# A change to a kernel

A Trainium2 kernel in raw Bass. Each change is traced through the code before it is run; then its result is given, and at the end why.

## The inputs

From the reference program:

~~~python
D_MODEL = 1024
BATCH = 1
SEQ = 1024
DEPTH = 1
CTX_LEN = 256
GRID_W = 64
D_MIX = D_MODEL
D_CONV = D_MIX // 2
D_RWKV = D_MIX - D_CONV
RWKV_HEAD = 64
RWKV_HEADS = D_RWKV // RWKV_HEAD
W_LORA = 64
A_LORA = 64
G_LORA = 128
N_DIR = 2
D_FF = ((8 * D_MODEL // 3 + 127) // 128) * 128
PROJ = 3 * D_CONV + 3 * D_RWKV + W_LORA + A_LORA + G_LORA
RMS_EPS = 1e-6
GN_EPS = 64e-5
DECAY_SCALE = math.exp(-0.5)
HEAD_DIM = 64
FOX_HEADS = 8
SB_HEADS = 4
POOL_GROUPS = 4
POOL_WINDOWS = (2, 4, 8, 16)
POOL_GROUP_DIM = 64
FOX_W = FOX_HEADS * HEAD_DIM
SB_W = SB_HEADS * HEAD_DIM
POOL_W = POOL_GROUPS * POOL_GROUP_DIM
D_MIX_2 = FOX_W + POOL_W + SB_W
Q_BLOCK = 128
EPS = 1e-6
NEG = -1e30
IN_SPLITS = (
    FOX_W, FOX_W, FOX_W, FOX_W,
    FOX_HEADS,
    POOL_W, POOL_W,
    SB_W, SB_W, SB_W, SB_W,
)
D_IN = sum(IN_SPLITS)
_drawn_inputs = setup_inputs
def setup_inputs(seed=0):
    out = dict(first_inputs(seed))
    for name, value in second_inputs(seed + 1).items():
        if name != "x":
            out[name + "_2"] = value
    return out
def setup_inputs(seed=0):
    import zlib
    import numpy as np
    out = dict(_drawn_inputs(seed))
    spreads = {}
    factors = {'ctx': 8.0,
     'c_ctx': 8.0,
     'ada_b': 3.484,
     'rw_w0': 2.736,
     'rw_w_up': 7.157,
     'rw_k_k': 8.0,
     'rw_k_a': 7.414,
     'rw_ln_g': 4.995,
     'rw_ln_b': 8.0,
     'ffn_conv_b': 8.0,
     'norm_g_2': 5.069,
     'q_norm_g_2': 8.0,
     'k_norm_g_2': 8.0,
     'pool_scale_2': 8.0}
    for name, (base, spread) in spreads.items():
        noise = np.random.default_rng([zlib.crc32(name.encode()), seed]).standard_normal(out[name].shape)
        drawn = base * np.exp(spread * noise) if base else spread * noise
        out[name] = __import__('jax').numpy.asarray(drawn.astype(out[name].dtype))
    for name, factor in factors.items():
        out[name] = (out[name] * factor).astype(out[name].dtype)
    return out
~~~

## The kernel

This version passes the check below. Parts that the changes do not touch are left out, as marked.

~~~python
import numpy as np
import concourse.bass as bass
import concourse.mybir as mybir
from contextlib import ExitStack
F32 = mybir.dt.float32
F32R = mybir.dt.float32r
BF16 = mybir.dt.bfloat16
ALU = mybir.AluOpType
ACT = mybir.ActivationFunctionType
P = 128
D = 1024
KD = D // P
SEQ, CTX = 1024, 256
TOK = CTX + SEQ
HEAD = 64
CH = 512
PAIRS = CH // P
NFF = 22
GRID_W = 64
GRID_H = SEQ // GRID_W
C = 64
# ... lines 22 to 26 left out
BANK = 512
# ... lines 28 to 71 left out
def projections(nc, d, t):
    NADA = 16 * P
    GADA = KD
    SLOTS_ADA = 3
# ... lines 76 to 93 left out
    TILES = [(("w", 0), None, 0), (("g", 0), None, 1), (("v", 0), None, 2), (("k", 0), ("w", 0), 0), (("r", 0), ("g", 0), 1)]
    slot = {name: s for name, _, s in TILES}
    for _n in range(1, PAIRS + 1):
# ... lines 97 to 102 left out
        for x in ("cc", "v", "cx", "k", "r", "cb") if _n < PAIRS else ("cc", "cx", "cb"):
            name = (x, _c if x[0] == "c" else _n)
            slot[name] = slot[_old[x]]
            TILES.append((name, _old[x], slot[name]))
    tile_no = {name: i for i, (name, _, _) in enumerate(TILES)}
    before = {name: old for name, old, _ in TILES}
# ... lines 109 to 116 left out
    with ExitStack() as st:
        sem = Sems(nc, st, "b_")
        sb = lambda n, s, dt=F32: st.enter_context(nc.sbuf_tensor("b_" + n, s, dt))
        raw = t["raw_in"]
        with nc.sbuf_tensor("b_ada_in", [P, SLOTS_ADA, NADA], F32) as ada_in:
            pass
# ... lines 123 to 151 left out
        pre = [[t["h_spare"][:, x, :, P * i:P * (i + 1)] for i in range(2)] for x in range(2)]
        block_bank = (ps[PS_HEADS], ps[PS_NORM])
        quarter = lambda h, b: slice(HEAD * h + HEAD // 2 * b, HEAD * h + HEAD // 2 * (b + 1))
# ... lines 155 to 161 left out
        def _(sp):
            def load_w(name):
                i = tile_no[name]
                sp.wait_ge(sem("lo"), i)
                sp.dma_start(raw, d["w1"][i]).then_inc(sem("raw"), 16)
# ... lines 167 to 242 left out
                sp.wait_ge(sem(f"ops_stored{j}"), 16 * (NJ // 2 * m + 1))
            for i in range(2):
                for x in range(2):
                    slot = 2 * i if x == 0 else SLOTS - 2 - 2 * i
                    sp.dma_start(pre[x][i], d["ops"][x, :, slot:slot + 2, :, C:3 * C].rearrange("p j q z -> p (j q) z")).then_inc(sem(f"pre{x}{i}"), 16)
            store_job(m, 2)
# ... lines 249 to 264 stand in the diff
            sp.wait_ge(sem("vt_stored"), 128 * PAIRS)
            sp.wait_ge(sem("bonus_stored"), 16 * PAIRS)
            sp.wait_ge(sem("conv_stored"), 16 * PAIRS)
        @block.tensor
        def _(pe):
            def sums(g):
# ... lines 271 to 291 left out
            def dense(x, n, g):
# ... lines 293 to 298 left out
                pe.wait_ge(sem("lo"), tile_no[(x, n)] + 1)
# ... lines 300 to 343 left out
            def scan_blocks(x, i):
                pe.wait_ge(sem(f"pre{x}{i}"), 16)
                pe.wait_ge(sem("bonus"), 2 * PAIRS)
                if i:
                    pe.wait_ge(sem(f"raw_blocks{x}"), i)
                still, moving = (1, 0) if x == 0 else (0, 1)
                src = pre[x][i].rearrange("p (j q) (a c) -> p j q a c", j=2, a=2)
# ... lines 351 to 424 left out
        def _(act):
            A = nc.scalar.activation
            def hi(x, n):
                i = tile_no[(x, n)]
                s = slot[(x, n)]
                act.wait_ge(sem("raw"), 16 * (i + 1))
# ... lines 431 to 438 left out
                A(weights(s)[0], raw, ACT.Copy).then_inc(sem("hi"), 1)
# ... lines 440 to 518 left out
            hi("w", 0)
# ... lines 520 to 524 left out
            hi("g", 0)
            inputs_hi(1)
            inputs_hi(2)
            hi("v", 0)
            mods = 0
            for x, g in (("w", 0), ("w", 1), ("g", 1), ("w", 2), ("g", 2)):
# ... lines 531 to 536 left out
                if (x, g) == ("w", 2):
                    hi("k", 0)
# ... lines 539 to 542 left out
            hi("r", 0)
            for x, g in V0_FIRST:
# ... lines 545 to 547 left out
                if (x, g) == ("k", 1):
                    hi("cc", 0)
# ... lines 550 to 559 left out
            hi("v", 1)
            for n in range(1, PAIRS):
# ... lines 562 to 566 left out
                hi("cx", c)
# ... lines 568 to 576 left out
                hi("k", n)
# ... lines 578 to 580 left out
                hi("r", n)
# ... lines 582 to 588 left out
                hi("cb", c)
# ... lines 590 to 593 left out
                hi("cc", c + 1)
                read("r", n, 2)
                hi(*(("v", n + 1) if n + 1 < PAIRS else ("cx", n)))
# ... lines 597 to 600 left out
            hi("cb", c)
# ... lines 602 to 605 left out
            tanhs(m, 4)
            powers(m, 4)
            tanhs(m, 5)
            read_cc(c, 2)
            powers(m, 5)
            for i in range(2):
# ... lines 612 to 617 stand in the diff
            def lo(x, n):
                s = slot[(x, n)]
                pool.wait_ge(sem("hi"), tile_no[(x, n)] + 1)
                TT(weights(s)[1], raw, weights(s)[0].bitcast(F32), ALU.subtract).then_inc(sem("lo"), 1)
            def sigmoids(m, j):
                s, n = j % 2, width(JOBS[j][0])
# ... lines 624 to 638 left out
            lo("w", 0)
            lo("g", 0)
            inputs_lo(1)
            inputs_lo(2)
            for x, n in (("v", 0), ("k", 0), ("r", 0), ("cc", 0)):
                lo(x, n)
# ... lines 645 to 647 left out
            lo("v", 1)
            for n in range(1, PAIRS):
# ... lines 650 to 652 left out
                lo("cx", c)
# ... lines 654 to 657 left out
                lo("k", n)
                parts(m, 5)
                lo("r", n)
# ... lines 661 to 663 left out
                lo("cb", c)
                lo("cc", c + 1)
                lo(*(("v", n + 1) if n + 1 < PAIRS else ("cx", n)))
            m = PAIRS - 1
            for j in range(2, NJ):
                sigmoids(m, j)
                parts(m, j)
                if j == 2:
                    lo("cb", m)
# ... lines 673 to 883 left out
def scan(nc, d, t):
    DIRS, HEADS = range(2), range(2)
    ROWS = [slice(HEAD * h, HEAD * h + HEAD) for h in HEADS]
    BATCH = 4
    NBATCH = STEPS // BATCH
    HB = C // 2
    R, KK, B, K = range(4)
    with ExitStack() as st:
# ... lines 892 to 897 stand in the diff
        bk = ring("bk", [P, PAIRS, 2, C], 2)
        y = sb("y", [P, PAIRS, SEQ])
        with ExitStack() as early:
            pre_ring = [[early.enter_context(nc.sbuf_tensor(f"c_pre{x}{i}", [P, 2, PAIRS, 2 * C], F32)) for i in range(2)] for x in DIRS]
        w1_raw = sb("w1_raw", [P, 2, KD // 2, P])
        w1_hi, w1_lo = sb("w1_hi", [P, 3, KD // 2, P], F32R), sb("w1_lo", [P, 3, KD // 2, P], F32R)
# ... lines 904 to 906 left out
        ud = ring("ud", [P, BATCH, PAIRS, C], 2)
        td = ring("td", [P, BATCH, PAIRS, C], 2)
        sc = ring("sc", [P, PAIRS, C], 2)
        yd, = zip(*ring("yd", [P, PAIRS, HB], 1))
        gg, = zip(*ring("gg", [P, PAIRS, C], 1))
        s1, = zip(*ring("s1", [P, PAIRS, C], 1))
        pre = [[slot[:].rearrange("p j q (a c) -> p a j q c", a=2) for slot in pre_ring[x]] for x in DIRS]
        raw, = zip(*ring("raw", [P, BATCH, PAIRS, C], 1))
        nb = sb("nb", [P, HB * (HB + 1)])
        ui = sb("ui", [P, HB * (HB + 1)])
        ti = sb("ti", [P, HB, HB])
        mul = sb("mul", [P, 2048])
        wi = sb("wi", [P, HB // 2 * HB // 2])
        bank = [[st.enter_context(nc.psum_tensor(f"c_ps{x}{n}", [P, BANK], F32)) for n in range(4)] for x in DIRS]
        S = lambda name, x: sem(f"{name}{x}")
        half = lambda ap, w=0: ap[:, PAIRS * C * w:PAIRS * C * (w + 1)].rearrange("p (q c) -> p q c", q=PAIRS)
        quad = lambda ap: ap[:].rearrange("p (q w c) -> p q w c", q=PAIRS, w=2)
        first = lambda ap: ap[:, 0:PAIRS * HB].rearrange("p (q c) -> p q c", q=PAIRS)
# ... lines 925 to 927 left out
        quarter = lambda h, b: slice(HEAD * h + HB * b, HEAD * h + HB * (b + 1))
        cols32 = lambda b: slice(HB * b, HB * (b + 1))
# ... lines 930 to 937 left out
        def _(sp):
            def wait(name, x, value):
                if value > 0:
                    sp.wait_ge(S(name, x), value)
            def load(x, u):
# ... lines 943 to 945 left out
                sp.dma_start(op_ring[x][u % 3][:], d["ops"][x, :, slot]).then_inc(S(f"loaded{u % 3}_", x), 16)
                sp.dma_start(vz[x][u % 3][OF_K], d["vts"][slot].rearrange("(h p) q v -> p h (q v)", h=2)).then_inc(S(f"loaded{u % 3}_", x), 16)
            def load_w1(n):
                if n >= 2:
                    sp.wait_ge(sem("w1_lo"), n - 1)
                done = sem(f"w1_raw{n}") if n < 3 else t["ahead"](f"w1_{n}")
# ... lines 952 to 955 left out
            def load_pre(i):
                for x in DIRS:
                    wait("p_pre", x, i - 3)
                    slot = min(slot_of(x, 2 * i), slot_of(x, 2 * i + 1))
                    sp.dma_start(pre_ring[x][i % 2][:].rearrange("p j q z -> p (j q) z"),
                                 d["ops"][x, :, slot:slot + 2, :, C:3 * C].rearrange("p j q z -> p (j q) z")).then_inc(S(f"pre{i % 2}_", x), 16)
            def store_raw(T):
                for x in DIRS:
                    wait("raw", x, 2 * T)
                    for h in HEADS:
                        for b in range(2):
# ... lines 967 to 974 stand in the diff
                sp.wait_ge(sem("ui"), T + 1)
                sp.dma_start(d["ub"][T].rearrange("x h b n r c -> (x h b n) (r c)"), ui[:, 0:HB * HB]).then_inc(sem("ub"), 16)
                sp.wait_ge(sem("ti"), T + 1)
                sp.dma_start(d["tb"][T].rearrange("x h b n r c -> (x h b n) (r c)"), ti[:].rearrange("p r c -> p (r c)")).then_inc(sem("tb"), 16)
            def load_inverse(T):
                def of_diag(x, src):
                    for h in HEADS:
                        for b in range(2):
                            sp.dma_start(ud[x][T % 2][quarter(h, b), :, :, cols32(b)].rearrange("p j q c -> p (j q) c"),
                                         src[T, x, h, b].rearrange("n r c -> r n c")).then_inc(S(f"inv{T % 2}_", x), 16)
                def of_level(x, src):
                    for h in HEADS:
                        sp.dma_start(td[x][T % 2][quarter(0, x), :, :, cols32(h)].rearrange("p j q c -> p (j q) c"),
                                     src[T, x, h, x].rearrange("n r c -> r n c")).then_inc(S(f"inv{T % 2}_", x), 16)
                for x in DIRS:
                    wait("p_z", x, BATCH * (T - 1))
                sp.wait_ge(sem("ub"), 16 * (T + 1))
                of_level(1, d["ub"])
                of_diag(0, d["ub"])
                sp.wait_ge(sem("tb"), 16 * (T + 1))
                of_level(0, d["tb"])
                of_diag(1, d["tb"])
            def step(s):
                for x in DIRS:
# ... lines 999 to 1002 left out
                if s == 1:
                    load_blocks(2)
                if s - 1 in pres and pres[s - 1] % 2:
                    load_blocks(pres[s - 1] // 2)
# ... lines 1007 to 1011 left out
                if s == 11:
                    for x in DIRS:
# ... lines 1014 to 1016 left out
                if s == 17:
                    for n in range(2, 5):
                        load_w1(n)
                if s in pres:
                    if pres[s] % 2:
# ... lines 1022 to 1028 stand in the diff
            load_pre(3)
            for x in DIRS:
                load(x, 1)
            load_pre(4)
            load_pre(5)
            store_raw(1)
            load_blocks(1)
            sp.wait_ge(sem("clear"), 1)
# ... lines 1037 to 1043 left out
        def _(pe):
# ... lines 1045 to 1051 left out
            def wait(name, x, value):
                if value > 0:
                    pe.wait_ge(S(name, x), value)
            def blocks(x, i):
                wait(f"pre{i % 2}_", x, 16 * (i // 2))
                wait("raw", x, i - 2)
                still, moving = (1, 0) if x == 0 else (0, 1)
                src, out = pre[x][i % 2], bank[x][3][:].rearrange("p (j q c) -> p j q c", j=2, q=PAIRS)
                for j in range(2):
                    mm = heads(out[:, j], (src[:, still, j], src[:, moving, j]))
                mm.then_inc(S("p_pre", x), 1)
            def token_major(x, u):
# ... lines 1064 to 1069 left out
                mm.then_inc(S("p_bk", x), 1)
            def triangles(x, u):
# ... lines 1072 to 1076 left out
                mm.then_inc(S("p_lm", x), 1)
            def level_y(x, u):
# ... lines 1079 to 1081 left out
                for q in range(PAIRS):
                    for h in HEADS:
                        mm = nc.tensor.matmul(first(bank[x][0])[quarter(h, 1 - x), q],
                                              lm[x][u % 2][quarter(0, x), h, q, 1, cols32(1 - x)],
                                              td[x][u // BATCH % 2][quarter(0, x), j, q, cols32(h)], start=True, stop=True)
                mm.then_inc(S("p_yd", x), 1)
            def last_u(x, u):
                wait("yd", x, u + 1)
                j = place(x, u)
                for q in range(PAIRS):
                    for h in HEADS:
                        mm = nc.tensor.matmul(first(bank[x][3])[quarter(h, x), q], yd[x][quarter(h, 1 - x), q],
                                              ud[x][u // BATCH % 2][quarter(h, 1 - x), j, q, cols32(1 - x)], start=True, stop=True)
                mm.then_inc(S("p_u", x), 1)
            def chain_g_values(x, s):
# ... lines 1097 to 1103 left out
                mm.then_inc(S("p_gv", x), 1)
            def chain_g_state(x, s):
                wait("p_gv", x, s + 1)
                wait("sc", x, s + 1)
                for q in range(PAIRS):
                    for rows in ROWS:
                        mm = nc.tensor.matmul(half(bank[x][2])[rows, q], op[x][s % 3][rows, KK, q], sc[x][s % 2][rows, q],
                                              start=False, stop=(q == PAIRS - 1))
                mm.then_inc(S("p_g", x), 1)
            def chain_z(x, s):
                wait("u", x, s + 1)
                wait("gg", x, s + 1)
                for q in range(PAIRS):
                    for h, rows in enumerate(ROWS):
                        mm = nc.tensor.matmul(z_out(x, h)[OF_B, q], ud[x][s // BATCH % 2][rows, place(x, s), q], gg[x][rows, q], start=True, stop=True)
                mm.then_inc(S("p_z", x), 1)
            def chain_s(x, s):
# ... lines 1121 to 1124 left out
                mm.then_inc(S("p_s", x), 1)
            def chain_y(x, s):
                wait("s1", x, s + 1)
                out = half(bank[x][2], 1)
                for q in range(PAIRS):
                    for rows in ROWS:
                        nc.tensor.matmul(out[rows, q], sc[x][s % 2][rows, q], op[x][s % 3][rows, R, q], start=(q == 0), stop=False)
# ... lines 1132 to 1134 left out
                mm.then_inc(S("p_y", x), 1)
            def both_dirs(part, *a):
                for x in DIRS:
# ... lines 1138 to 1142 left out
            for x in DIRS:
                wait("raw", x, 4)
            both_dirs(level_y, 0)
            both_dirs(last_u, 0)
            for s in range(STEPS):
# ... lines 1148 to 1162 left out
                if s in pres:
                    for x in DIRS:
                        wait("raw", x, pres[s] - 1)
# ... lines 1166 to 1168 left out
        def _(act):
            def wait(name, x, value):
                if value > 0:
                    act.wait_ge(S(name, x), value)
            def copy(out, src, scale=1.0):
                return nc.scalar.activation(out, src, ACT.Copy, scale=scale)
            def blocks(x, i):
                wait("p_pre", x, i - 1)
                if i >= 4:
                    act.wait_ge(sem("pb"), 128 * (i // 2 - 1))
                j = i % 2 * 2
                copy(raw[x][:, j:j + 2].rearrange("p j q c -> p (j q c)"), bank[x][3][:]).then_inc(S("raw", x), 1)
            def token_major(x, u):
                wait("p_bk", x, u + 1)
                copy(bk[x][u % 2][:].rearrange("p q h c -> p (q h c)"), bank[x][0][:]).then_inc(S("bk", x), 1)
            def level_y(x, u):
                wait("p_yd", x, u + 1)
                copy(yd[x][:], first(bank[x][0])).then_inc(S("yd", x), 1)
            def last_u(x, u):
                wait("p_u", x, u + 1)
                for h in HEADS:
                    a = copy(ud[x][u // BATCH % 2][quarter(h, x), place(x, u), :, cols32(1 - x)],
                             first(bank[x][3])[quarter(h, x)], -1.0)
                a.then_inc(S("u", x), 1)
            def chain_g(x, s):
                wait("p_g", x, s + 1)
                copy(gg[x][:], half(bank[x][2])).then_inc(S("gg", x), 1)
            def chain_z(x, s):
# ... lines 1197 to 1199 left out
                a.then_inc(S("zc", x), 1)
            def chain_y(x, s):
                wait("p_y", x, s + 1 - NCTX)
                copy(y[:, :, tokens(x, s)], half(bank[x][2], 1)).then_inc(S("yo", x), 1)
            def both_dirs(part, *a):
                for x in DIRS:
# ... lines 1206 to 1226 left out
        def _(dve):
            TT, TS, STT = nc.vector.tensor_tensor, nc.vector.tensor_scalar, nc.vector.scalar_tensor_tensor
            def wait(name, x, value):
                if value > 0:
                    dve.wait_ge(S(name, x), value)
            def chain_y(x, s):
# ... lines 1233 to 1235 left out
                TT(part, part, half(bank[x][2], 1), ALU.add).then_inc(S("yo", x), 1)
# ... lines 1237 to 1241 left out
            def triangles(x, u):
                wait("p_lm", x, u + 1)
                for h in HEADS:
                    TT(lm[x][u % 2][:, h], quad(bank[x][h]), bc(t["c_tri"][:, x], 1, PAIRS), ALU.mult).then_inc(S("lm", x), 1)
            def chain_s(x, s):
                wait("p_s", x, s + 1)
                TT(s1[x][:], sc[x][s % 2][:], half(bank[x][2]), ALU.add).then_inc(S("s1", x), 1)
                wait("s1", x, s + 1)
                TT(sc[x][1 - s % 2][:], s1[x][:], bc(t["pend"][:, x, slot_of(x, s)], 2, C), ALU.mult).then_inc(S("sc", x), 1)
            def tiles(buf, m, row, col):
                n, size = HB // (2 * m), 2 * m * (HB + 1)
                start = row * HB + col
                part = buf[:, 0:n * size].rearrange("p (b z) -> p b z", z=size)
                end = start + m * HB
                if end > size:
                    return buf[:, start:end].rearrange("p (b i c) -> p b i c", b=1, c=HB)[:, :, :, 0:m]
                return part[:, :, start:end].rearrange("p b (i c) -> p b i c", c=HB)[:, :, :, 0:m]
# ... lines 1259 to 1263 left out
            def dots(out, left, right, negate):
# ... lines 1265 to 1270 left out
                done(last)
                if m == 4:
                    done(TT(term(0, 2), term(0, 2), term(2, 2), ALU.add))
                if negate:
                    done(STT(out=out, in0=term(0), scalar=-1.0, in1=term(1), op0=ALU.mult, op1=ALU.subtract))
# ... lines 1276 to 1288 stand in the diff
                    diag = lambda buf: buf[:, 1:HB * HB:2 * (HB + 1)]
                    done(TS(diag(ui), diag(nb), -1.0, None, ALU.mult))
                    for z in (2, 4):
                        n = HB // (2 * z)
                        flat_w = wi[:, 0:n * z * z]
                        dots(flat_w, tiles(nb, z, 0, z), tiles(ui, z, z, z), True)
                        dots(tiles(ui, z, 0, z), tiles(ui, z, 0, 0), flat_w.rearrange("p (b i k) -> p b i k", b=n, i=z), False)
                    for b in range(2):
                        dot(w8[:, b], tiles(nb, 8, 0, 8)[:, b], tiles(ui, 8, 8, 8)[:, b], False)
                if part == 1:
                    for b in range(2):
                        dot(tiles(ui, 8, 0, 8)[:, b], tiles(ui, 8, 0, 0)[:, b], w8[:, b], True)
                    dot(w[:, :, top], n12[:, :, top], u22[:, top, top], False)
                if part == 2:
                    dot(w[:, :, low], n12, u22[:, :, low], False)
                    dve.sem_inc(sem("w_last"), 1)
                    dot(u12[:, low], u11[:, low, low], w[:, low], True)
# ... lines 1306 to 1320 stand in the diff
                triangles(x, 0)
            for part in range(2):
                blocks(1, part)
            for s in range(STEPS):
                if s + 1 < STEPS:
                    for x in DIRS:
                        triangles(x, s + 1)
                for x in DIRS:
                    chain_s(x, s)
                for x in DIRS if s >= MET else ():
                    chain_y(x, s)
                if s == 0:
                    blocks(1, 2)
                T, part = (s + 7) // BATCH, (s + 7) % BATCH
                if T < NBATCH:
# ... lines 1336 to 1341 stand in the diff
                    pool.wait_ge(sem("tb"), 16 * T)
                nc.gpsimd.tensor_copy(ti[:], ui[:, 0:HB * HB].rearrange("p (r c) -> p c r", c=HB)).then_inc(sem("ti"), 1)
            for k in range(KD // 2):
                pool.wait_ge(sem(f"hc{k}"), 16)
                nc.gpsimd.tensor_copy(hc[:, k, 0], hc[:, k, 1].bitcast(F32)).then_inc(sem("hc_hi"), 1)
                pool.wait_ge(sem("hc_hi"), k + 1)
# ... lines 1348 to 1353 left out
def mix_up(nc, d, t):
# ... lines 1355 to 1360 left out
    with ExitStack() as st:
        sem = Sems(nc, st, "e_")
        sb = lambda n, s, dt=F32: st.enter_context(nc.sbuf_tensor("e_" + n, s, dt))
        hc, h2, x1, y = t["hc"], t["h2"], t["x"], t["y"]
        hi, lo = t["h2_hi"], t["h2_lo"]
        w1_raw, w1_hi, w1_lo = t["w1_raw"], t["w1_hi"], t["w1_lo"]
        w2_raw, w2_hi, w2_lo = t["w2_raw"], t["w2_hi"], t["w2_lo"]
        with ExitStack() as early:
            at_first = lambda n, s: early.enter_context(nc.sbuf_tensor("e_" + n, s, F32))[:]
# ... lines 1370 to 1373 left out
        raw = sb("raw_up", [P, 2, KD, P])
        main_hi, main_lo = sb("main_hi", [P, 4, CONV, P], F32R), sb("main_lo", [P, 4, CONV, P], F32R)
        with ExitStack() as norming:
            squared, total = (norming.enter_context(nc.sbuf_tensor("e_" + n, [P, 2, BANK], F32))[:] for n in ("squared", "total"))
# ... lines 1378 to 1381 left out
        with nc.sbuf_tensor("e_whole0", [P, KD, BANK], F32) as whole0:
# ... lines 1383 to 1394 left out
        a_of = {A11: raw[:, 0, 0:CONV], A12: raw[:, 0, CONV:KD], S1: raw[:, 1, 0:CONV], A22: raw[:, 1, CONV:KD]}
# ... lines 1396 to 1406 left out
        b_of = lambda rows, g: (hi[:, rows, cols(g)], lo[:, rows, cols(g)])
# ... lines 1408 to 1418 left out
        t["z_ahead"] = [raw[:, m].rearrange("p k c -> p (k c)").rearrange("p (n c) -> p n c", c=BANK) for m in range(2)]
# ... lines 1420 to 1426 left out
        def _(sp):
# ... lines 1428 to 1455 left out
            sp.dma_start(raw[:], d["w_ffn"][0]).then_inc(sem("raw_first"), 16)
# ... lines 1457 to 1459 left out
            def load_up(i):
                sp.wait_ge(sem(f"w_lo{A22}"), i)
                sp.dma_start(raw[:], d["w_ffn"][i]).then_inc(sem("raw"), 16)
            def store(i):
                sp.wait_ge(sem("z"), i + 1)
                sp.dma_start(d["zs"][i], z[:]).then_inc(sem("stored") if i < NFF - 2 else t["ahead"]("z_stored"), 16)
            load_up(1)
            for i in range(1, NFF):
                if i + 1 < NFF:
                    load_up(i + 1)
                else:
                    sp.wait_ge(sem(f"w_lo{S4}"), made(S4, NFF - 1))
                    sp.wait_ge(sem("prod"), base(NFF - 1) + made_by[S2])
                    for s in range(2):
                        sp.dma_start(t["raw_down"][:, s], d["w_down"][s][:, 0:NFF // 2]).then_inc(t["ahead"](f"down{s}"), 16)
                    sp.wait_ge(sem(f"w_lo{A22}"), made(A22, NFF - 1))
                    sp.wait_ge(sem("stored"), 16 * 4)
                    for m in range(2):
                        sp.dma_start(t["z_ahead"][m], d["zs"][2 * m:2 * m + 2, :, cols(0)].rearrange("n p c -> p n c")).then_inc(t["ahead"](f"z{m}"), 16)
# ... lines 1479 to 1481 left out
        def _(pe):
# ... lines 1483 to 1513 left out
            def scan_part(g, n):
# ... lines 1515 to 1517 left out
                for k in range(CONV):
                    if q == 0:
                        pe.wait_ge(sem("mix_lo"), k + 1)
                    for m, (w, x) in enumerate(((w2_hi, hi), (w2_hi, lo), (w2_lo, hi))):
# ... lines 1522 to 1560 left out
            for n, (s, g) in enumerate(UP_FIRST):
                for slot in ((A11, A12), (S1, A22))[s]:
                    pe.wait_ge(sem(f"w_lo{slot}"), 1)
                for k in range(KD):
# ... lines 1565 to 1567 left out
                    for m, (w, x) in enumerate(((w_hi, hi), (w_hi, lo), (w_lo, hi))):
# ... lines 1569 to 1573 left out
            def plain_turn(i):
                for s in range(2):
                    for g in G:
# ... lines 1577 to 1582 left out
                        for k in range(KD):
                            slot = ((A11, A12), (S1, A22))[s][k // CONV]
                            for m, (w, x) in enumerate(((w_hi, hi), (w_hi, lo), (w_lo, hi))):
# ... lines 1586 to 1613 left out
        def _(act):
            A = nc.scalar.activation
            def w1_high(n):
                act.wait_ge(t["ahead"](f"w1_{n}") if n < 5 else sem(f"w1_raw{n}"), 16)
# ... lines 1618 to 1638 left out
            def mix_high(j):
                act.wait_ge(sem("gated"), j + 1)
                A(hi[:, CONV + j], y[:, j], ACT.Copy).then_inc(sem("mix_hi"), 1)
# ... lines 1642 to 1653 left out
            def normed_high(g, k):
                act.wait_ge(sem("pre"), KD * g + k + 1)
                A(whole[g][:, k], whole[g][:, k], ACT.Identity, bias=shift[:, k:k + 1]).then_inc(sem("shifted"), 1)
                act.wait_ge(sem("shifted"), KD * g + k + 1)
                A(hi[:, k, cols(g)], whole[g][:, k], ACT.Copy).then_inc(sem("n_hi"), 1)
# ... lines 1659 to 1691 left out
            def up_high(slot, i):
                if i == 0:
                    act.wait_ge(sem("raw_first"), 16)
                elif slot in (A11, A12, A22) or i < PLAIN:
                    act.wait_ge(sem("raw"), 16 * i)
                else:
                    act.wait_ge(sem("sum_w"), 4 * (i - PLAIN) + (S1, S2, S3, S4).index(slot) + 1)
                if i == PLAIN and slot in (S3, S4):
                    act.wait_ge(sem("pre"), 2 * KD)
# ... lines 1701 to 1791 left out
        def _(pool):
# ... lines 1793 to 1799 left out
            def mix_low(j):
                pool.wait_ge(sem("mix_hi"), j + 1)
                TT(lo[:, CONV + j], y[:, j], hi[:, CONV + j].bitcast(F32), ALU.subtract).then_inc(sem("mix_lo"), 1)
            def normed_low(g, k):
                pool.wait_ge(sem("n_hi"), KD * g + k + 1)
                TT(lo[:, k, cols(g)], whole[g][:, k], hi[:, k, cols(g)].bitcast(F32), ALU.subtract).then_inc(sem("n_lo1"), 1)
# ... lines 1806 to 1808 left out
            def sum_w(slot, i):
                at = 4 * (i - PLAIN)
                if slot == S1:
                    pool.wait_ge(sem("raw"), 16 * i)
# ... lines 1813 to 1872 left out
        def _(dve):
# ... lines 1874 to 1906 left out
            def pre(g, k):
                if k == 0:
                    dve.wait_ge(sem("row_r"), g + 1)
                STT(out=whole[g][:, k], in0=x1[:, k, cols(g)], scalar=gain[:, k:k + 1], in1=total[:, g], op0=ALU.mult, op1=ALU.mult
                    ).then_inc(sem("pre"), 1)
            def normed_low(g, k):
                dve.wait_ge(sem("n_hi"), KD * g + k + 1)
                TT(lo[:, k, cols(g)], whole[g][:, k], hi[:, k, cols(g)].bitcast(F32), ALU.subtract).then_inc(sem("n_lo0"), 1)
            def all_low(g):
                for par in range(2):
                    dve.wait_ge(sem(f"n_lo{par}"), CONV * (g + 1))
# ... lines 1918 to 2073 left out
def ffn_down(nc, d, t, sem, mem):
# ... lines 2075 to 2079 left out
    z_hi, z_lo, z_raw, raw = mem["z_hi"], mem["z_lo"], mem["z_raw"], t["raw_down"]
# ... lines 2081 to 2094 left out
    def load_w(sp, n):
        g, j, b = UNITS[n]
        sp.wait_ge(sem("w_lo0"), (n - 2) // 2 + 1) if n % 2 == 0 else sp.wait_ge(sem("w_lo1"), (n - 2) // 2 + 1)
        sp.dma_start(raw[:, n % 2], d["w_down"][j][:, PART * b:PART * (b + 1)]).then_inc(sem(f"w_raw{n % 2}"), 16)
# ... lines 2099 to 2121 left out
    def store_late(sp):
# ... lines 2123 to 2125 left out
        sp.wait_ge(t["ahead"]("z_stored"), 16)
# ... lines 2127 to 2209 left out
    def split_z(act, m):
        g, j = m // ZT, m % ZT
        if m < 2:
            act.wait_ge(t["ahead"](f"z{m}"), 16)
# ... lines 2214 to 2221 left out
    def split_w(act, n):
        if n < 2:
            act.wait_ge(t["ahead"](f"down{n}"), 16)
# ... lines 2225 to 2228 left out
        nc.scalar.activation(w_hi[w_slot(n)], raw[:, n % 2], ACT.Copy).then_inc(sem("w_hi"), 1)
# ... lines 2230 to 2380 left out
    def vector(dve):
# ... lines 2382 to 2385 left out
        TT(w_lo[1], raw[:, 1], w_hi[1].bitcast(F32), ALU.subtract).then_inc(sem("w_lo1"), 1)
# ... lines 2387 to 2425 left out
def attention(nc, d, t):
    QT = SEQ // P
    SB, FOX = 2, 4
    TURNS = SB + FOX
# ... lines 2430 to 2434 left out
    AHEAD = [(FF, 0), (PX[0], 0), (PG[0], 0), (PX[1], 0), (PG[1], 0)]
    START = [(FF, 0), (PX[0], 0), (FF, 1), (PX[0], 1)]
    TILES = [n for n, _ in AHEAD] + [f"{n}{m}" for m in range(TURNS) for n in "qkvg"]
# ... lines 2438 to 2461 left out
    with ExitStack() as st:
        sem = Sems(nc, st, "g_")
        sb = lambda n, s, dt=F32: st.enter_context(nc.sbuf_tensor("g_" + n, s, dt))
        x, raw_down = t["x"], t["raw_down"]
        raw = raw_down[:, :, 0:KD]
        w_hi, w_lo = ([t["w_2"][:, :, 2 * P * i + P * a:2 * P * i + P * (a + 1)] for i in range(2)] for a in range(2))
        with nc.sbuf_tensor("g_z_hi", [P, NFF, BANK], F32R) as z_hi:
# ... lines 2469 to 2477 left out
        with ExitStack() as early:
            at_first = lambda n, s: early.enter_context(nc.sbuf_tensor("g_" + n, s, F32R))[:]
# ... lines 2480 to 2494 left out
        sc, px = logits, pt[:].rearrange("p x b c -> p x (b c)")
        ps = [st.enter_context(nc.psum_tensor(f"g_ps{n}", [P, BANK], F32)) for n in range(2)]
        pb = [st.enter_context(nc.psum_tensor(f"g_pb{n}", [P, 2 * BANK], F32)) for n in range(3)]
        ahead_bank = [ps[1][:], pb[0][:, 0:BANK], pb[0][:, BANK:2 * BANK], ps[0][:]]
        turned = [pb[2][:, 0:BANK], pb[2][:, BANK:2 * BANK]]
        piece = lambda n: negc[:, n // 2, BANK * (n % 2):BANK * (n % 2 + 1)]
        h_hi, h_lo, ident = [h0_hi[:], h1_hi[:]], [h0_lo[:], h1_lo[:]], t["c_ident"]
        down = ffn_down(nc, d, t, Sems(nc, st, "f_"), {
            "z_hi": z_hi, "z_lo": z_lo, "z_raw": negc[:].rearrange("p s (n c) -> p s n c", c=BANK), "w_hi": down_hi, "w_lo": down_lo,
            "stage": [piece(n) for n in range(4)], "r1": v[:, 0:BANK], "r3": v[:, BANK:SEQ], "h_hi": h_hi, "h_lo": h_lo, "gain": gain, "gated": v[:],
            "ps": [pb[1][:, cols(g)] for g in range(2)] + [ps[0][:]], "sums_ps": turned})
# ... lines 2506 to 2510 left out
        final_bank = [pb[b][:, cols(g)] for b in range(2) for g in range(2)]
# ... lines 2512 to 2514 left out
        def _(sp):
            def load(w):
                sp.wait_ge(sem("lo"), w - 1)
                sp.dma_start(raw[:, w % 2], d["w2"][w]).then_inc(sem(f"raw{w % 2}"), 16)
# ... lines 2519 to 2538 left out
            for w in range(2):
                sp.wait_ge(down["sem"](f"w_lo{w}"), down["units"] // 2)
                sp.dma_start(raw[:, w], d["w2"][w]).then_inc(t["ahead"](f"w2_{w}"), 16)
# ... lines 2542 to 2593 left out
        def _(pe):
            def bank_free(c):
                if c > 3:
                    pe.wait_ge(sem("read"), c - 3 if c <= NAHEAD else c)
                return ahead_bank[c % 4] if c < NAHEAD else ps[1][:]
            def dense(n, g):
                w, c = tile_no[n], chunk[(n, g)]
                if g == 0:
                    pe.wait_ge(sem("lo"), w + 1)
# ... lines 2603 to 2618 left out
                pe.wait_ge(sem("read"), chunk[(f"v{m}", g)] + 1)
# ... lines 2620 to 2630 left out
            def scores(i):
# ... lines 2632 to 2636 left out
                    pe.wait_ge(sem("read"), chunk[(f"k{n}", p // 4)] + 1)
# ... lines 2638 to 2643 left out
                for at, to in parts(p):
                    for h in range(2):
                        nc.tensor.matmul(pb[h][:, at:to], q[b][head(h), qs], k[b][head(h), at:to], start=True, stop=(to < keys(p)))
                for h in range(2):
                    nc.tensor.matmul(pb[h][:, keys(p) - P:keys(p)], ident_b, causal_b if fox else strict_b, start=False,
                                     stop=True).then_inc(sem(f"scores{h}"), 1)
            def turn_weights(i, h):
# ... lines 2651 to 2655 left out
                src = s2 if n < FOX else sc
# ... lines 2657 to 2677 left out
            def out_part(c):
                j, g = c // 2, c % 2
                w = OUT0 + j
                if g == 0:
                    pe.wait_ge(sem("lo"), w + 1)
                if c == 0:
                    pe.wait_ge(sem("read"), len(CHUNKS))
# ... lines 2685 to 2694 left out
            def out_final(f):
                g, j = f // KD, f % KD
                s, k = (OUT0 + KD) % 2, MIX[2 + LAST]
                if f == 0:
                    pe.wait_ge(sem("lo"), OUT0 + KD + 1)
# ... lines 2700 to 2713 left out
            for w in range(2, 5):
                for g in range(2):
                    dense(TILES[w], g)
            pe.wait_ge(sem("wpool"), 64)
            for p in range(QT):
                project_dense(0, p)
                project_after(0, p)
                if p in (1, 3):
                    j = p // 2
                    pe.wait_ge(sem("pooled"), j + 1)
                    for g in range(2):
                        mm = nc.tensor.matmul(pb[1 + j][:, cols(g)], wpool[:, j], px[:, j, cols(g)], start=True, stop=True)
                    mm.then_inc(sem("pool_out"), 1)
            pe.wait_ge(sem("read"), NAHEAD)
# ... lines 2728 to 2754 left out
        def _(act):
            A = nc.scalar.activation
            def split_hi(w):
                if w < 2:
                    act.wait_ge(t["ahead"](f"w2_{w}"), 16)
                else:
                    act.wait_ge(sem(f"raw{w % 2}"), 16 * (w // 2))
                    if w - 2 < OUT0:
                        act.wait_ge(sem("chunk"), chunk[(TILES[w - 2], 1)] + 1)
                    else:
                        act.wait_ge(sem("part"), 2 * (w - 2 - OUT0) + 2)
                A(w_hi[w % 2], raw[:, w % 2], ACT.Copy).then_inc(sem("hi"), 1)
# ... lines 2767 to 2773 left out
                A(sq[:, 0, cols(g)], src, ACT.Copy).then_inc(sem("read"), 1)
# ... lines 2775 to 2783 left out
                      ).then_inc(sem("read"), 1)
# ... lines 2785 to 2794 left out
                    A(vt[m % 2][:, 4 * g:4 * g + 4].rearrange("p b c -> p (b c)"), there(f"t{m}", g), ACT.Copy).then_inc(sem("read"), 1)
# ... lines 2796 to 2799 left out
                        act.wait_ge(sem("read"), chunk[(("sq", "sk")[x] + str(m), 1)] + 1)
# ... lines 2801 to 2819 left out
            def betas(i, h):
# ... lines 2821 to 2823 left out
                A(sc[:, h, 0:keys(p)], pb[h][:, 0:keys(p)], ACT.Sigmoid)
                A(s2[:, h, 0:keys(p)], pb[h][:, 0:keys(p)], ACT.Sigmoid, scale=-1.0).then_inc(sem(f"weights{h}"), 1)
            down["scalar"](act)
            act.wait_ge(down["sem"]("x3_stored"), 64)
# ... lines 2828 to 2835 left out
                A(px[:, j, cols(g)], there(PX[j], g), ACT.Copy).then_inc(sem("read"), 1)
            read_ff(0)
            read_px(0, 0)
            act.wait_ge(down["sem"]("w_lo1"), down["units"] // 2)
# ... lines 2840 to 2845 left out
            act.wait_ge(sem("read"), 3)
# ... lines 2847 to 2887 left out
        def _(pool):
            def split_lo(w):
                pool.wait_ge(sem("hi"), w + 1)
                nc.gpsimd.tensor_tensor(w_lo[w % 2], raw[:, w % 2], w_hi[w % 2].bitcast(F32), ALU.subtract).then_inc(sem("lo"), 1)
# ... lines 2892 to 2896 left out
            pool.wait_ge(down["sem"]("w_lo0"), down["units"] // 2)
# ... lines 2898 to 2930 left out
        def _(dve):
# ... lines 2932 to 2935 left out
                dve.wait_ge(sem("read"), chunk[(FF, 1)] + 1)
# ... lines 2937 to 2944 left out
                dve.wait_ge(sem("read"), chunk[(PX[j], 1)] + 1)
# ... lines 2946 to 2958 left out
                dve.wait_ge(sem("read"), chunk[(n, g)] + 1)
                return STT(out=dst[:, cols(g)], in0=dst[:, cols(g)], scalar=1.0, in1=sq[:, 0, cols(g)], op0=ALU.add, op1=ALU.mult)
            def pool_out(j):
# ... lines 2962 to 2966 left out
                    dve.wait_ge(down["sem"]("x3_stored"), 128)
                STT(out=out, in0=halves(pb[1 + j][:]), scalar=half_scale[:, j:j + 1], in1=halves(gs[j][:]), op0=ALU.mult,
# ... lines 2969 to 2972 left out
                dve.wait_ge(sem("read"), chunk[(f"{AT[p][0]}{m}", g)] + 1)
# ... lines 2974 to 2992 left out
            def maxed(i, h):
# ... lines 2994 to 2999 left out
                nc.vector.tensor_tensor_reduce(out=logits[:, h, 0:keys(p)], in0=pb[h][:, 0:keys(p)], in1=negc[:, h, 0:keys(p)], scale=1.0,
# ... lines 3001 to 3003 left out
            def left(i, h):
                p = i % QT
                x, y = sc[:, h, 0:keys(p)], s2[:, h, 0:keys(p)]
# ... lines 3007 to 3100 left out
SCRATCH = {"ops": [2, P, SLOTS, PAIRS, 4 * C], "vts": [SLOTS, P, PAIRS, C], "mixd": [P, KD, SEQ], "sgs": [P, SEQ],
           "zs": [NFF, P, SEQ], "x1s": [P, KD, SEQ], "x3s": [P, KD, SEQ], "mix2": [2, P, KD, SEQ], "cums": [8, SEQ],
           "pb": [STEPS // 4, 2, 2, 2, 4 * PAIRS, C // 2, C // 2], "ub": [STEPS // 4, 2, 2, 2, 4 * PAIRS, C // 2, C // 2],
           "tb": [STEPS // 4, 2, 2, 2, 4 * PAIRS, C // 2, C // 2]}
def program(nc):
# ... lines 3106 to 3108 left out
    with ExitStack() as whole:
        ahead = Sems(nc, whole, "ahead_")
        keep = lambda st, n, s, dt=F32, **k: st.enter_context(nc.sbuf_tensor(n, s, dt, **k))[:]
        t = {"vec": keep(whole, "vec", [P, NVEC]), "con": keep(whole, "con", [P, NKEPT]),
             "mod": keep(whole, "mod", [P, 2, 48]), "silu_c": keep(whole, "silu_c", [P, KD, 2]),
             "c_eps": keep(whole, "eps", [P, 1]), "c_gneps": keep(whole, "gneps", [P, 1]),
             "ahead": ahead}
# ... lines 3116 to 3119 left out
                t["c_" + n] = t["con"][:, at:at + m]
        t["c_invcount"] = t["c_invcount"].rearrange("p (x c) -> p x c", x=2)
        with ExitStack() as mixer:
            t["con_mixer"] = keep(mixer, "con_mixer", [P, NCON - NKEPT], side="right")
            tri, reset = (t["con_mixer"][:, CONS[n][0] - NKEPT:sum(CONS[n]) - NKEPT] for n in ("tri", "reset"))
            t["c_tri"] = tri.rearrange("p (x w c) -> p x w c", x=2, w=2)
            t["c_reset"] = reset.rearrange("p (x c) -> p x c", x=2)
            t["pend"] = keep(mixer, "pend", [P, 2, SLOTS, PAIRS], side="right")
            with ExitStack() as st:
                t["raw_in"] = keep(st, "raw_in", [P, KD, P])
                t["c_row"] = keep(st, "c_row", [P, D])
                with nc.sbuf_tensor("h_spare", [P, 2, KD, TOK], F32) as spare:
                    t["h_spare"] = spare[:]
                t["h_hi"], t["h_lo"] = keep(st, "h_hi", [P, KD, TOK], F32R), keep(st, "h_lo", [P, KD, TOK], F32R)
                projections(nc, d, t)
            scan(nc, d, t)
        with ExitStack() as rest:
            keep(rest, "line_rest", [P, 24], side="right")
            with nc.sbuf_tensor("x", [P, KD, SEQ], F32, side="right") as x:
                t["x"] = x[:]
            t["w_2"] = keep(rest, "w_2", [P, KD, SEQ], F32R, side="right")
            with ExitStack() as st:
# ... lines 3142 to 3146 left out
                with ExitStack() as up:
# ... lines 3148 to 3153 left out
                    with nc.sbuf_tensor("whole1", [P, KD, BANK], F32, side="right") as whole1:
# ... lines 3155 to 3160 left out
def constants():
# ... lines 3162 to 3166 left out
    before = [s < u, s > u]
# ... lines 3168 to 3170 left out
    win = np.array([[2] * HEAD + [4] * HEAD, [8] * HEAD + [16] * HEAD]).T[:, :, None]
# ... lines 3172 to 3174 left out
def kernel(**a):
# ... lines 3176 to 3183 left out
    def column(v):
        return v.reshape(-1, P).T
    def featmajor(x):
        return np.ascontiguousarray(x.T.reshape(KD, P, x.shape[0]).transpose(1, 0, 2))
# ... lines 3188 to 3202 left out
    given = {
# ... lines 3204 to 3206 left out
        "ada_rows": a["ada_w"][0].T[2 * D:].reshape(32, P, D), "c_in": a["c"],
# ... lines 3208 to 3223 left out
    return np.ascontiguousarray(out.reshape(D, SEQ).T)[None]
~~~

## The check

Each version is built for the chip and then run in the instruction-level simulator with its race detector on. The run must end, and the outputs must be finite and agree with the reference within bounds. A version can fail by a data race, a semaphore race, a deadlock, NaN or inf, wrong values, a read of memory that it has not written, or a refusal by the build. The simulator fills memory that was never written with NaN and refuses most reads of bytes that still belong to an earlier tile.

## Change 1, to the kernel above

~~~diff
--- before.py
+++ after.py
@@ -249,16 +249,13 @@
             store_bonus(m)
             store_job(m, 3)
             store_job(m, 4)
-            for i in range(2):
-                for x in range(2):
-                    sp.wait_ge(sem(f"raw_blocks{x}"), i + 1)
-                    for h in range(2):
-                        for b in range(2):
-                            sp.dma_start(d["pb"][0, x, h, b, 2 * PAIRS * i:2 * PAIRS * (i + 1)].rearrange("n r c -> r n c"),
-                                         pre[x][i][quarter(h, b), :, C // 2 * b:C // 2 * (b + 1)]).then_inc(sem("pb"), 16)
             store_job(m, 5)
+            sp.wait_ge(sem("pb"), 256)
+            sp.wait_ge(sem("hi"), len(TILES))
+            sp.wait_ge(sem("lo"), len(TILES))
+            sp.dma_start(raw, d["pb"][0].rearrange("x h b n r c -> (x h b n) (r c)").rearrange("p (k c) -> p k c", k=KD)
+                         ).then_inc(t["ahead"]("nb0"), 16)
             store_conv(m)
-            sp.wait_ge(sem("pb"), 256)
             sp.wait_ge(sem("sg_stored"), 16)
             for j in range(2):
                 sp.wait_ge(sem(f"ops_stored{j}"), 16 * NJ // 2 * PAIRS)
@@ -612,6 +609,11 @@
                 for x in range(2):
                     act.wait_ge(sem(f"p_blocks{x}"), i + 1)
                     A(pre[x][i][:, :, 0:C], block_bank[x][:].rearrange("p (n c) -> p n c", c=C), ACT.Copy).then_inc(sem(f"raw_blocks{x}"), 1)
+                    act.wait_ge(sem(f"raw_blocks{x}"), i + 1)
+                    for h in range(2):
+                        for b in range(2):
+                            act.dma_start(d["pb"][0, x, h, b, 2 * PAIRS * i:2 * PAIRS * (i + 1)].rearrange("n r c -> r n c"),
+                                          pre[x][i][quarter(h, b), :, C // 2 * b:C // 2 * (b + 1)]).then_inc(sem("pb"), 16)
         @block.gpsimd
         def _(pool):
             TT, TS = nc.gpsimd.tensor_tensor, nc.gpsimd.tensor_scalar
@@ -892,6 +894,8 @@
         sem = Sems(nc, st, "c_")
         sb = lambda n, s, dt=F32: st.enter_context(nc.sbuf_tensor("c_" + n, s, dt))
         ring = lambda n, s, many: [[sb(f"{n}{x}{i}", s) for i in range(many)] for x in DIRS]
+        with nc.sbuf_tensor("c_nb0", [P, HB * (HB + 1)], F32) as nb0:
+            pass
         hc = sb("hc", [P, KD // 2, 2, SEQ], F32R)
         op_ring = ring("op", [P, PAIRS, 4 * C], 3)
         op = [[slot[:].rearrange("p q (a c) -> p a q c", a=4) for slot in op_ring[x]] for x in DIRS]
@@ -967,8 +971,8 @@
                             sp.dma_start(d["pb"][T, x, h, b].rearrange("n r c -> r n c"),
                                          raw[x][quarter(h, b), :, :, cols32(b)].rearrange("p j q c -> p (j q) c")).then_inc(sem("pb"), 16)
             def load_blocks(T):
-                if T:
-                    sp.wait_ge(sem("pb"), 128 * T)
+                sp.wait_ge(sem("pb"), 128 * T)
+                if T > 1:
                     sp.wait_ge(sem("w_last"), T)
                 sp.dma_start(nb[:, 0:HB * HB], d["pb"][T].rearrange("x h b n r c -> (x h b n) (r c)")).then_inc(sem("nb"), 16)
             def store_blocks(T):
@@ -1022,7 +1026,6 @@
                         store_raw(pres[s] // 2)
                     if pres[s] + 2 < 2 * NBATCH:
                         load_pre(pres[s] + 2)
-            load_blocks(0)
             for x in DIRS:
                 load(x, 0)
             load_pre(2)
@@ -1276,13 +1279,17 @@
                 else:
                     done(TT(out, cube(term(0)), cube(term(1)), ALU.add))
             def blocks(T, part):
+                nb = nb_of(T)
                 m = HB // 2
                 w = wi[:].rearrange("p (i k) -> p i k", i=m)
                 top, low = slice(0, m // 2), slice(m // 2, m)
                 n12, u11, u12, u22 = (tiles(*a)[:, 0] for a in ((nb, m, 0, m), (ui, m, 0, 0), (ui, m, 0, m), (ui, m, m, m)))
                 w8 = wi[:, 0:2 * 64].rearrange("p (b i k) -> p b i k", b=2, i=8)
                 if part == 0:
-                    dve.wait_ge(sem("nb"), 16 * (T + 1))
+                    if T:
+                        dve.wait_ge(sem("nb"), 16 * T)
+                    else:
+                        dve.wait_ge(t["ahead"]("nb0"), 16)
                     if T:
                         dve.wait_ge(sem("ub"), 16 * T)
                         dve.wait_ge(sem("ti"), T)
@@ -1306,15 +1313,11 @@
                 if part == 3:
                     dot(u12[:, top], u11[:, top], w, True)
                     dve.sem_inc(sem("ui"), 1)
+            nb_of = lambda T: nb if T else nb0
             nc.vector.memset(ui[:], 0.0).then_inc(sem("ui_clear"), 1)
             dve.wait_ge(sem("ui_clear"), 1)
             nc.vector.memset(ui[:, 0:HB * HB:HB + 1], 1.0).then_inc(sem("ui_clear"), 1)
             dve.wait_ge(sem("ui_clear"), 2)
-            for x in DIRS:
-                nc.vector.memset(sc[x][0][:], 0.0).then_inc(S("sc", x), 1)
-                for par in range(2):
-                    z = nc.vector.memset(ud[x][par][:], 0.0)
-            z.then_inc(sem("clear"), 1)
             for part in range(4):
                 blocks(0, part)
             for x in DIRS:
@@ -1336,6 +1339,12 @@
                     blocks(T, part)
         @block.gpsimd
         def _(pool):
+            for x in DIRS:
+                for par in range(2):
+                    z = nc.gpsimd.memset(ud[x][par][:], 0.0)
+            z.then_inc(sem("clear"), 1)
+            for x in DIRS:
+                nc.gpsimd.memset(sc[x][0][:], 0.0).then_inc(S("sc", x), 1)
             for T in range(NBATCH):
                 pool.wait_ge(sem("ui"), T + 1)
                 if T:
~~~

### Trace

1. The hunks, in order.
 - Projections, SP: the 16 `pb` stores and their `raw_blocks` waits leave. New are waits on `pb` 256, `hi` and `lo` at `len(TILES)`, and a DMA of `d["pb"][0]` into `raw`, signalling `ahead` `nb0`. The later `pb` wait goes.
 - Projections, ACT: the 16 stores are issued here after `raw_blocks{x}`.
 - Scan allocation: `c_nb0` `[P, 1056]` is opened and closed before `hc`.
 - `load_blocks`: `pb` wait for every T, `w_last` wait only for T > 1; `load_blocks(0)` removed.
 - DVE `blocks`: `nb` becomes `nb_of(T)`, with wait `nb` 16·T or `nb0` 16.
 - DVE: memsets of `sc` and `ud` removed; Pool receives them, with `clear` and `sc`.

2. ACT stores. `A(pre[x][i][:, :, 0:C], ...)` increments `raw_blocks{x}`, then `act.wait_ge(sem(f"raw_blocks{x}"), i + 1)` precedes the DMAs. For i=0, x=0 the value is 1, for i=1, x=1 it is 2, each with one incrementer. The Trainium skill allows ACT to issue hardware-generated DMAs, and the wait on the completing activation covers the engine-to-DMA read. Two i, two x, two h and two b give 16 DMAs, so `pb` ends at exactly 256. A total that only all sixteen can make is safe despite partial increments.

3. Does moving the stores create a cycle? SP now blocks at `pb` 256 before `store_conv(m)`. ACT reaches its stores after `powers(m, 5)`, and PE's `scan_blocks` needs `pre{x}{i}`, `bonus` and `raw_blocks`; the `pre` loads are issued by SP before line 249. The old SP also waited for both `raw_blocks` before `store_conv(m)`, and even before `store_job(m, 5)`, which now comes earlier. The new order asks for nothing later than the old one did, apart from DMA completions and hi/lo. The ACT stores are that engine's last printed lines, so no later ACT work is held.

4. Can `hi` and `lo` reach `len(TILES)`? TILES holds 5, then 6 for each of n=1,2,3, then 3 for n=4: 26. Pool runs `lo` for w0, g0, v0, k0, r0, cc0 and v1 (7), six per trip for n=1..3 (18), then `lo("cb", m)` (1): 26. ACT's `hi` has the same 26 names, ending with `hi("cb", c)`. The per-tile waits `tile_no + 1` confirm one increment per tile. Both finish without SP's tail: `lo("cb", m)` is at j == 2.

5. Is `raw` free when the new DMA writes it? Its printed readers are `A(weights(s)[0], raw, ACT.Copy)` and `TT(weights(s)[1], raw, ...)`; both counts are complete. The last load had landed, because `hi` waits `16 * (i + 1)`. No load follows: the tail from line 249 on is visible and contains no `load_w`. The source is DRAM written by the 16 stores, and `pb` 256 means all landed.

6. Shapes. `pb[0]` is `[2,2,2,16,32,32]`; `(x h b n)` is 128 rows, `(r c)` is 1024, split as 8 × 128. `raw` is `[128, 8, 128]`. They match, and each partition is one 32 × 32 block, as in the old `nb` load.

7. Does `nb0` name the bytes of `raw_in`? In the mixer, `con_mixer` and `pend` sit on the right; `raw_in` is the first left allocation inside `st`. After `st` closes, the first left allocation in `scan` is `c_nb0`, so it starts at the same byte. `raw_in` is 4096 B, `nb0` 4224 B. Its first 1024 elements are the block; the last 32 fall where `c_row` began.

8. Are those last 32 elements read? `tiles` uses `n * size` = 1056 elements as a view, but an element sits at b·2m·33 + row·32 + col with row, col < 2m, so the largest is 31·33 = 1023. `diag` runs from 1 below 1024. No unwritten tail element is consumed. Handles used after their context has closed are also how `pre_ring` works.

9. `hc` now lies over `nb0`. `hc[:, 0, 0]` occupies bytes 0 to 4095 and `hc[:, 0, 1]` starts at 4096. The printed writer of `hc[:, k, 0]` is Pool's copy after its T loop. That loop waits `ui` at T + 1, and the first `ui` increment follows `blocks(0, 3)`, past every read of `nb0`. A load into `hc[:, 0, 1]` can touch only the unread tail. The SP lines that load `hc` are left out, but Pool reads `hc[:, k, 1]` after `hc{k}`, consistent with that half. The removed scope reserves no extra space.

10. `nb_of(T)` inside `blocks` makes `nb` local, and it is assigned before `n12`, `diag(nb)` and all `tiles(nb, ...)`. The lambda takes the outer `nb`, and is defined before the first call. For T=0 the read follows `dve.wait_ge(t["ahead"]("nb0"), 16)`, one DMA's full count.

11. Counts for later T. `store_raw(1)` is the scan's first store: 8 DMAs, 128, so `load_blocks(1)` at 128 is exact. It may overlap `blocks(0)`, which no longer reads `nb`. Its signal makes `nb` 16, matching `blocks(1)`. `load_blocks(2)` waits `w_last` 2, reached in `blocks(1, 2)` after the last use of `n12`; `blocks(2)` then waits 32. For the last T the pattern is `w_last` T and `nb` 16·T. The removed first-round `w_last` wait protected only `nb` bytes that block 0 now leaves alone.

12. `ud` clears on Pool. Four memsets precede one `clear` increment on the last. Could an earlier one still be writing? The Trainium skill warns that consecutive Pool instructions are no barrier between cores, but each core is FIFO on its own partitions, and the last instruction completes only when all eight cores are done. Every memset covers the same partitions, so `clear` covers all four. SP waits `clear` before the inverse loads, and PE reads zeros only behind them.

13. `sc` clears on Pool. PE's `chain_g_state` waits `sc` 1 at s=0. DVE's `chain_s` reads `sc[x][0]` with only `p_s` in front; does that reach Pool's write? Pool increments `sc`, PE waits and gives `p_g`, ACT gives `gg`, `chain_z` waits on that, and `p_s` follows. PE's `chain_s` waits are left out, though PE completes matmuls in order. DVE's first `sc` increment is therefore after Pool's, so value 1 has one possible source per direction.

14. Pool's memsets stand before its first `ui` wait and need nothing, so they cannot hold a cycle. Operands are fp32 SBUF, legal for Pool. `clear` still reaches 1 once.

15. Weighing. The riskiest new access is DVE's read of `nb0`, written as `raw_in` across the phase boundary. It is closed by the `hi`/`lo`/`pb` waits before the DMA, the `nb0` wait before the read, and the `ui` chain before `hc` overwrites it. Remaining doubt lies in unseen `hc` lines and in the extra persistent semaphore. The forecast is a pass.

Verdict before the run: it passes the check (chance of passing: 83 in 100).

### Result

The version read memory that it had not written, or went out of bounds.

~~~text
RuntimeError: Attempt to read data for sbuf tensor c_nb0 (id: 28) accessed memory that's potentially conflicting with
  - raw_in (line 3120, 
~~~

## Trying a fix

The message, cut after `raw_in (line 3120, `, refuses a read through `c_nb0` because its bytes still belong to `raw_in`. The change's `sp.dma_start(raw, ...)` writes 1024 elements per partition through `raw`, which is `t["raw_in"]`. In `scan`, `c_nb0` is opened on the same starting byte, but nothing is ever written through it. `blocks(0, 0)` waits for `nb0` and then reads `diag(nb)`, so time order is right and ownership is wrong. The destination of that DMA set it off. Writer and reader must share one tensor. Reading through `raw_in` would not do: `tiles` slices 1056 elements and `raw_in` holds 1024. A 1056-element tensor opened and closed just before `raw_in`, as `h_spare` is before `h_hi`, serves both phases at the same address.

~~~diff
--- before.py
+++ after.py
@@ -254,5 +254,5 @@
             sp.wait_ge(sem("hi"), len(TILES))
             sp.wait_ge(sem("lo"), len(TILES))
-            sp.dma_start(raw, d["pb"][0].rearrange("x h b n r c -> (x h b n) (r c)").rearrange("p (k c) -> p k c", k=KD)
+            sp.dma_start(t["nb0"][:, 0:C // 2 * (C // 2)], d["pb"][0].rearrange("x h b n r c -> (x h b n) (r c)")
                          ).then_inc(t["ahead"]("nb0"), 16)
             store_conv(m)
@@ -895,6 +895,5 @@
         sb = lambda n, s, dt=F32: st.enter_context(nc.sbuf_tensor("c_" + n, s, dt))
         ring = lambda n, s, many: [[sb(f"{n}{x}{i}", s) for i in range(many)] for x in DIRS]
-        with nc.sbuf_tensor("c_nb0", [P, HB * (HB + 1)], F32) as nb0:
-            pass
+        nb0 = t["nb0"]
         hc = sb("hc", [P, KD // 2, 2, SEQ], F32R)
         op_ring = ring("op", [P, PAIRS, 4 * C], 3)
@@ -3136,4 +3135,6 @@
             t["pend"] = keep(mixer, "pend", [P, 2, SLOTS, PAIRS], side="right")
             with ExitStack() as st:
+                with nc.sbuf_tensor("nb0", [P, C // 2 * (C // 2 + 1)], F32) as nb0:
+                    t["nb0"] = nb0
                 t["raw_in"] = keep(st, "raw_in", [P, KD, P])
                 t["c_row"] = keep(st, "c_row", [P, D])
~~~

The DMA and the DVE reads now use one tensor, so block 0's bytes belong to what reads them. The write covers elements 0 to 1023, and no read goes past 1023, so `c_row` is left alone. The tensor is closed before `raw_in` opens and takes no extra space. The `hi`, `lo` and `pb` waits still guard the write. The Pool memsets and unseen `hc` loads may hide a second fault, but a pass is much likelier. Chance of passing: 84 in 100.

The patched version passed the check.

The run confirms that one tensor for the DMA's write and DVE's reads satisfies the ownership check; it was not run on a chip. The block goes through the same bytes under the same waits, so the patch only quiets the check. It gives up no overlap and keeps the whole change. The printed code shows no second place to mend. The other hunks, among them the Pool memsets, passed together and were not tested alone.

## Why change 1 failed

The stated check decides: most reads are refused while their bytes belong to an earlier tile, whatever waits stand before them, and this read was. Before the change `load_blocks(0)` filled `nb` and `blocks(0, 0)` read `nb`, one tensor within `scan`.

On a chip, not run, likely only the checker objects: a compute operand carries a start address and steps, not a tensor name, and the `ahead` wait orders the read after the landed DMA.

The trace in hindsight. Step 7 went wrong. It asked "Does `nb0` name the bytes of `raw_in`?" and took a matching start byte as enough. Step 15 then closed the read with semaphore waits, assuming that order plus equal addresses makes an alias readable. Listing the writers of `c_nb0` in the printed code would have given none: every printed use of it, through `nb_of(0)`, is a read.

Step 8's comparison, "also how `pre_ring` works", is true but gives this read no support. `load_pre` writes `pre_ring[x][i % 2]` and `pre` reads that same handle, so a closed scope is tolerated there because the tensor matches.

The arithmetic of steps 2, 4, 7 and 8 holds: 16 stores, 26 tiles, 4096 and 4224 B, and a largest element of 31·33 = 1023. The unwritten tail was not at fault: the patched version keeps the same width and fills only 1024 elements.

To carry over. When a buffer is handed from one phase to the next through overlapping allocations, find the write that fills it through the same tensor, or a view of it, as the read uses; equal addresses and a correct wait do not satisfy this simulator's ownership check.
